# MoE token gather: one shared pass for the main and side slots of a paired turn, with one-hot storage, PSUM layout, evacuation and semaphore counts to match

A Trainium2 kernel in raw Bass, reviewed for correctness before it was run.

## The reference

~~~python
import jax
import jax.numpy as jnp
from jax import lax
import numpy as np
D_MODEL = 1024
BATCH = 1
SEQ = 256
DEPTH = 2
GRID_W = 64
CTX_LEN = 256
CHUNK = 128
ROWS_PER_CHUNK = CHUNK // GRID_W
A_GROUPS = 4
A_DIM = 128
A_WIDTH = A_GROUPS * A_DIM
B_HEADS = 4
B_DIM = 128
B_WIDTH = B_HEADS * B_DIM
MIX_WIDTH = A_WIDTH + B_WIDTH
REC_HEADS = 8
REC_DK = 128
REC_DV = 128
REC_WIDTH = REC_HEADS * REC_DV
SCAN_CHUNK = 64
D_FF = 2816
N_EXPERTS = 8
TOP_K = 2
D_EXPERT = 3584
EPS = 1e-6
F_FLOOR = 1e-30
kernel_name = 'hybrid_fourier_gmlp_hgrn2_moe_dit'
def rmsnorm(x, gain):
    xf = x.astype(jnp.float32)
    y = xf * lax.rsqrt(jnp.mean(xf * xf, axis=-1, keepdims=True) + EPS)
    return (y * gain.astype(jnp.float32)).astype(x.dtype)
def ada_mod(cond, w, b):
    m = jax.nn.silu(cond) @ w + b
    return jnp.split(m[..., None, :], 6, axis=-1)
def modulate(h, shift, scale):
    return h * (1.0 + scale) + shift
def even_mixer(h, w_in, gmlp_w, gmlp_b, w_out, n_chunks):
    bsz, t, _ = h.shape
    p = h @ w_in
    a = p[..., :A_WIDTH].reshape(bsz, t, A_GROUPS, A_DIM)
    uv = jax.nn.gelu(p[..., A_WIDTH:], approximate=False).reshape(bsz, t, 2, B_HEADS, B_DIM)
    u, v = uv[:, :, 0], uv[:, :, 1]
    ya = jnp.real(jnp.fft.fft2(a.astype(jnp.float32), axes=(1, 3), norm='ortho'))
    vf = v.astype(jnp.float32)
    vn = (vf - jnp.mean(vf, axis=-1, keepdims=True)) * lax.rsqrt(jnp.var(vf, axis=-1, keepdims=True) + EPS)
    vn = vn.reshape(bsz, n_chunks, CHUNK, B_HEADS, B_DIM)
    z = jnp.einsum('hts,bnshc->bnthc', gmlp_w.astype(jnp.float32), vn) + gmlp_b.astype(jnp.float32).T[:, :, None]
    yb = u.astype(jnp.float32) * z.reshape(bsz, t, B_HEADS, B_DIM)
    y = jnp.concatenate([ya.reshape(bsz, t, A_WIDTH), yb.reshape(bsz, t, B_WIDTH)], axis=-1)
    return y.astype(h.dtype) @ w_out
def split_heads(a):
    return a.reshape(a.shape[0], a.shape[1], REC_HEADS, -1)
def hgrn_gates(z, lb):
    lb = lb.reshape(REC_HEADS, REC_DK)
    f = lb + (1.0 - lb) * jax.nn.sigmoid(z)
    log_f = jnp.log(jnp.maximum(f, F_FLOOR))
    k = (1.0 - lb) * jax.nn.sigmoid(-z)
    return k, log_f
def rec_query_gate(p):
    q = jax.nn.silu(split_heads(p[..., :REC_WIDTH].astype(jnp.float32))) * REC_DK ** -0.5
    g = p[..., REC_WIDTH:2 * REC_WIDTH]
    return q, g
def rec_state_inputs(p_state, lb_fwd, lb_bwd):
    zf, zb, i = [split_heads(a.astype(jnp.float32)) for a in jnp.split(p_state, 3, axis=-1)]
    return i, hgrn_gates(zf, lb_fwd), hgrn_gates(zb, lb_bwd)
def gla_scan(q, k, v, log_f, s0):
    bsz, t, nh, _ = q.shape
    nc = t // SCAN_CHUNK
    def chunks(a):
        return a.reshape(bsz, nc, SCAN_CHUNK, nh, a.shape[-1]).transpose(1, 0, 3, 2, 4)
    lower = jnp.tril(jnp.ones((SCAN_CHUNK, SCAN_CHUNK), dtype=bool))[:, :, None]
    def step(s, blk):
        qc, kc, vc, gc = blk
        b = jnp.cumsum(gc, axis=2)
        diff = b[:, :, :, None, :] - b[:, :, None, :, :]
        decay = jnp.where(lower, jnp.exp(jnp.where(lower, diff, 0.0)), 0.0)
        scores = jnp.einsum('bhtd,bhsd,bhtsd->bhts', qc, kc, decay)
        o = scores @ vc + jnp.einsum('bhtd,bhde->bhte', qc * jnp.exp(b), s)
        b_end = b[:, :, -1:, :]
        s_new = jnp.exp(b_end[:, :, 0, :, None]) * s + jnp.einsum('bhsd,bhse->bhde', kc * jnp.exp(b_end - b), vc)
        return s_new, o
    s_fin, o = lax.scan(step, s0, (chunks(q), chunks(k), chunks(v), chunks(log_f)))
    return o.transpose(1, 0, 3, 2, 4).reshape(bsz, t, nh, -1), s_fin
def gla_final_state(k, v, log_f):
    b = jnp.cumsum(log_f, axis=1)
    return jnp.einsum('bthd,bthe->bhde', k * jnp.exp(b[:, -1:] - b), v)
def flip(a):
    return jnp.flip(a, axis=1)
def bidir_scan(q, i, fwd, bwd, s_fwd, s_bwd):
    o_f, sf_out = gla_scan(q, fwd[0], i, fwd[1], s_fwd)
    o_b, sb_out = gla_scan(flip(q), flip(bwd[0]), flip(i), flip(bwd[1]), s_bwd)
    return o_f + flip(o_b), sf_out, sb_out
def rec_output(o, g, gain, w_out, dtype):
    bsz, t = o.shape[:2]
    y = rmsnorm(o, gain.reshape(REC_HEADS, REC_DV)) * jax.nn.silu(split_heads(g.astype(jnp.float32)))
    return y.reshape(bsz, t, REC_WIDTH).astype(dtype) @ w_out
def swiglu(h, w1, w3, w2):
    return (jax.nn.silu(h @ w1) * (h @ w3)) @ w2
def moe_swiglu(h, router_w, w1, w3, w2):
    logits = (h @ router_w).astype(jnp.float32)
    top_v, top_i = lax.top_k(logits, TOP_K)
    top_p = jax.nn.softmax(top_v, axis=-1)
    comb = jnp.sum(jax.nn.one_hot(top_i, N_EXPERTS, dtype=jnp.float32) * top_p[..., None], axis=-2).astype(h.dtype)
    y = jnp.zeros_like(h)
    for e in range(N_EXPERTS):
        y = y + comb[..., e:e + 1] * swiglu(h, w1[e], w3[e], w2[e])
    return y
def setup_inputs(seed: int = 0) -> dict:
    key = jax.random.key(seed)
    ks = jax.random.split(key, 24)
    n_even = (DEPTH + 1) // 2
    n_odd = DEPTH // 2
    def nrm(k, shape, scale):
        return jax.random.normal(k, shape, jnp.float32) * scale
    def gain(k, shape, noise=0.02):
        return 1.0 + nrm(k, shape, noise)
    return {
        'x': nrm(ks[0], (BATCH, SEQ, D_MODEL), 1.0),
        'c': nrm(ks[1], (BATCH, D_MODEL), 1.0),
        'ctx': nrm(ks[2], (BATCH, CTX_LEN, D_MODEL), 1.0),
        'c_ctx': nrm(ks[3], (D_MODEL,), 1.0),
        'w_ada': nrm(ks[4], (DEPTH, D_MODEL, 6 * D_MODEL), 0.5 * D_MODEL ** -0.5),
        'b_ada': nrm(ks[5], (DEPTH, 6 * D_MODEL), 0.02),
        'norm_mix': gain(ks[6], (DEPTH, D_MODEL)),
        'norm_ffn': gain(ks[7], (DEPTH, D_MODEL)),
        'norm_out': gain(ks[8], (D_MODEL,)),
        'w_in_even': nrm(ks[9], (n_even, D_MODEL, A_WIDTH + 2 * B_WIDTH), D_MODEL ** -0.5),
        'gmlp_w': nrm(ks[10], (n_even, B_HEADS, CHUNK, CHUNK), 0.5 * CHUNK ** -0.5),
        'gmlp_b': gain(ks[11], (n_even, B_HEADS, CHUNK)),
        'w_out_even': nrm(ks[12], (n_even, MIX_WIDTH, D_MODEL), MIX_WIDTH ** -0.5),
        'w_in_odd': nrm(ks[13], (n_odd, D_MODEL, 5 * REC_WIDTH), D_MODEL ** -0.5),
        'rec_lb': gain(ks[14], (n_odd, 2, REC_WIDTH), 0.1),
        'rec_norm': gain(ks[15], (n_odd, REC_WIDTH)),
        'w_out_odd': nrm(ks[16], (n_odd, REC_WIDTH, D_MODEL), REC_WIDTH ** -0.5),
        'ffn_w1': nrm(ks[17], (n_even, D_MODEL, D_FF), D_MODEL ** -0.5),
        'ffn_w3': nrm(ks[18], (n_even, D_MODEL, D_FF), D_MODEL ** -0.5),
        'ffn_w2': nrm(ks[19], (n_even, D_FF, D_MODEL), D_FF ** -0.5),
        'router_w': nrm(ks[20], (n_odd, D_MODEL, N_EXPERTS), D_MODEL ** -0.5),
        'moe_w1': nrm(ks[21], (n_odd, N_EXPERTS, D_MODEL, D_EXPERT), D_MODEL ** -0.5),
        'moe_w3': nrm(ks[22], (n_odd, N_EXPERTS, D_MODEL, D_EXPERT), D_MODEL ** -0.5),
        'moe_w2': nrm(ks[23], (n_odd, N_EXPERTS, D_EXPERT, D_MODEL), D_EXPERT ** -0.5),
    }
def reference(x, c, ctx, c_ctx, w_ada, b_ada, norm_mix, norm_ffn, norm_out,
              w_in_even, gmlp_w, gmlp_b, w_out_even,
              w_in_odd, rec_lb, rec_norm, w_out_odd,
              ffn_w1, ffn_w3, ffn_w2, router_w, moe_w1, moe_w3, moe_w2):
    bsz, n_lat, _ = x.shape
    rows = n_lat // GRID_W
    lat_chunks = rows // ROWS_PER_CHUNK
    ctx_chunks = ctx.shape[1] // CHUNK
    lb_soft = jax.nn.softmax(rec_lb.astype(jnp.float32), axis=0)
    lower_bounds = jnp.clip(jnp.cumsum(lb_soft, axis=0) - lb_soft[:1], 0.0, 1.0)
    zero_state = jnp.zeros((bsz, REC_HEADS, REC_DK, REC_DV), jnp.float32)
    xc = ctx
    for layer in range(DEPTH):
        last = layer == DEPTH - 1
        j = layer // 2
        sh_m, sc_m, g_m, sh_f, sc_f, g_f = ada_mod(c, w_ada[layer], b_ada[layer])
        sh_mc, sc_mc, g_mc, sh_fc, sc_fc, g_fc = ada_mod(c_ctx, w_ada[layer], b_ada[layer])
        h = modulate(rmsnorm(x, norm_mix[layer]), sh_m, sc_m)
        if layer % 2 == 0:
            y = even_mixer(h, w_in_even[j], gmlp_w[j], gmlp_b[j], w_out_even[j], lat_chunks)
            if not last:
                hc = modulate(rmsnorm(xc, norm_mix[layer]), sh_mc, sc_mc)
                xc = xc + g_mc * even_mixer(hc, w_in_even[j], gmlp_w[j], gmlp_b[j], w_out_even[j], ctx_chunks)
            x = x + g_m * y
        else:
            lb_f, lb_b = lower_bounds[j, 0], lower_bounds[j, 1]
            w_in = w_in_odd[j]
            hc = modulate(rmsnorm(xc, norm_mix[layer]), sh_mc, sc_mc)
            if last:
                ic, fwc, bwc = rec_state_inputs(hc @ w_in[:, 2 * REC_WIDTH:], lb_f, lb_b)
                s_f = gla_final_state(fwc[0], ic, fwc[1])
                s_b = gla_final_state(flip(bwc[0]), flip(ic), flip(bwc[1]))
            else:
                pc = hc @ w_in
                qc, gc = rec_query_gate(pc)
                ic, fwc, bwc = rec_state_inputs(pc[..., 2 * REC_WIDTH:], lb_f, lb_b)
                oc, s_f, s_b = bidir_scan(qc, ic, fwc, bwc, zero_state, zero_state)
                xc = xc + g_mc * rec_output(oc, gc, rec_norm[j], w_out_odd[j], xc.dtype)
            p = h @ w_in
            q, g = rec_query_gate(p)
            i, fw, bw = rec_state_inputs(p[..., 2 * REC_WIDTH:], lb_f, lb_b)
            o, _, _ = bidir_scan(q, i, fw, bw, s_f, s_b)
            x = x + g_m * rec_output(o, g, rec_norm[j], w_out_odd[j], x.dtype)
        hf = modulate(rmsnorm(x, norm_ffn[layer]), sh_f, sc_f)
        if layer % 2 == 0:
            x = x + g_f * swiglu(hf, ffn_w1[j], ffn_w3[j], ffn_w2[j])
            if not last:
                hfc = modulate(rmsnorm(xc, norm_ffn[layer]), sh_fc, sc_fc)
                xc = xc + g_fc * swiglu(hfc, ffn_w1[j], ffn_w3[j], ffn_w2[j])
        else:
            x = x + g_f * moe_swiglu(hf, router_w[j], moe_w1[j], moe_w3[j], moe_w2[j])
            if not last:
                hfc = modulate(rmsnorm(xc, norm_ffn[layer]), sh_fc, sc_fc)
                xc = xc + g_fc * moe_swiglu(hfc, router_w[j], moe_w1[j], moe_w3[j], moe_w2[j])
    return rmsnorm(x, norm_out)
_drawn_inputs = setup_inputs
def setup_inputs(seed=0):
    import zlib
    import numpy as np
    out = dict(_drawn_inputs(seed))
    spreads = {}
    factors = {'ctx': 8.0,
     'c_ctx': 8.0,
     'norm_mix': 6.547,
     'norm_ffn': 10.754,
     'norm_out': 9.193,
     'gmlp_b': 6.526,
     'rec_norm': 25.106}
    for name, (base, spread) in spreads.items():
        noise = np.random.default_rng([zlib.crc32(name.encode()), seed]).standard_normal(out[name].shape)
        drawn = base * np.exp(spread * noise) if base else spread * noise
        out[name] = jnp.asarray(drawn.astype(out[name].dtype))
    for name, factor in factors.items():
        out[name] = (out[name] * factor).astype(out[name].dtype)
    return out
~~~

## The kernel before

This version passed the check below.

Parts that the change does not touch are left out, as marked.

~~~python
from contextlib import ExitStack
import numpy as np
import concourse.bass as bass
from concourse import mybir
F32 = mybir.dt.float32
F32R = mybir.dt.float32r
U8 = mybir.dt.uint8
U32 = mybir.dt.uint32
I32 = mybir.dt.int32
ALU = mybir.AluOpType
ACT = mybir.ActivationFunctionType
AX = mybir.AxisListType
P = 128
D = 1024
KT = D // P
N_LAT = 256
N_CTX = 256
NT = N_LAT + N_CTX
TT = NT // P
LT = N_LAT // P
A_G = 4
B_H = 4
HEADS = 8
HG = 2
NG = HEADS // HG
G_UNITS = 10
OUT_SLOT = 4
R_W = HEADS * P
D_FF = 2816
N_EXP = 8
D_EXP = 3584
EPS = 1e-6
F_FLOOR = 1e-30
LN_NONE = -100.0
BANK = 512
UNIT = 1024
R = 6
LEAD = 5
FF_COLS = 256
FF_IT = D_FF // FF_COLS
FF_HALF = [(0, 6), (6, FF_IT - 6)]
HID_AHEAD = [{f: (f,) for f in range(4, 12)}, {4: (4,), 5: (5,), 6: (6, 7, 8, 9)}]
CB = D_EXP // BANK
EXP_KT = D_EXP // P
UP_UNITS = CB * 8
EXP_UNITS = UP_UNITS + EXP_KT
U_IN_EVEN = 0
U_OUT_EVEN = U_IN_EVEN + 12
U_FFN = U_OUT_EVEN + 8
U_IN_ODD = U_FFN + FF_IT * 6
U_OUT_ODD = U_IN_ODD + 40
U_MOE = U_OUT_ODD + 8
C_ID, C_ONE, C_IOTA, C_TRI, C_SEL = 0, 128, 256, 384, 512
C_RES = 520
A_THIRDS = 6
A_COLS = 2048
A_SLOTS = 3
A_FFN = {}
# ... lines 59 to 61 left out
A_PE = 4 * KT
A_ACC = A_SLOTS - 1
DFT_CS, DFT_CT, DFT_ST = 0, 256, 768
Y_EVEN, Y_ODD = N_LAT // 2 + 1, N_LAT // 2 - 1
C_DFT = 1280
LEVELS = [1, 2, 4, 8, 16, 32, 64]
C_MASK = len(LEVELS) * P
V_C, V_CC, V_NMIX, V_NFFN, V_NOUT, V_LB, V_RNORM, V_ROWS = 0, 8, 16, 32, 48, 56, 72, 80
SH_M, SC_M, G_M, SH_F, SC_F, G_F = range(6)
ARENA = 14336
X_ROWS = 0
M_A, M_U, M_V, M_ACS, M_GW, M_DFT, M_TMP = 0, 2048, 4096, 6144, 10240, 10752, 12032
MASK_F = 4096
VEC_ROWS, B_ROWS = 12544, 12672
FIRST_INV = 12288
STATS = 13056
GB_ROW = 13312
ADA_ROW = 13824
A_SLOT_AT = [(4096, 9728), (6144, 8192), (6144, 8192), (8192, 10240), (8192, 10240), (8192, 10240)]
NORM_ORDER = [range(KT), (0, 1, 2, 3, 5, 6, 7, 4), (4, 5, 6, 7, 0, 1, 2, 3), range(KT)]
NORM_BANK = [3, 3, 4, 4, 3]
NORM_XC = [None, 0, 0, 4096]
RESID_AT = [0, 0, 16, 24, 32]
NORM_AT = [6144, 8192, 8192, 8192, 8192]
F_HID, F_SIL = 0, 6144
G_LAT = HG * N_LAT
R_KF, R_T, R_KB, R_LF, R_LB, R_V, R_Q, R_G = (G_LAT * k for k in (0, 2, 4, 6, 8, 10, 12, 13))
R_SET = 14 * G_LAT
X_ACC, X_HID, X_SIL, X_Y, X_OUT = 0, 2048, 2560, 3072, 4096
SLOTS = 128
HALF = SLOTS // 2
X_SQ, X_XG = 0, 2048
X_G, X_SPR, X_YS, X_HS, X_SS = 4096, 4608, 5120, 5632, 5888
M_RING = 14
M_SPACE = 6144
QUART = SLOTS // 4
KINDS = "MPSQS"
M_COL = {0: 0, 1: 2, 3: 1}
S_COL = {1: 4, 2: 3, 3: 6, 4: 5, 5: 7}
Q_TURN = KINDS.index("Q")
S_BANK = {"S": 0, "P": 7, "Q": 7}
CAPS = [SLOTS, SLOTS + QUART, SLOTS, HALF, HALF, HALF, QUART, HALF]
FIXED = len(KINDS)
M_TURNS = sum(k != "S" for k in KINDS)
S_TURNS = sum(k != "M" for k in KINDS)
N_OVER = 5
COL_OVER = N_EXP
NO_COL = N_EXP + N_OVER
T_LOOP, T_OVER, T_EXPERT = 0, 1, 2
LEVELS2 = 2 * N_EXP
W_KEY, W_SORT, W_ORD, W_CNT, W_CAP, W_SEL, W_PRE, W_PICK, W_OVER, W_TMP, W_LEFT, W_COMB = (
    X_YS + k for k in (0, 8, 16, 32, 40, 56, 72, 96, 160, 240, 400, 432))
def m_index(tau):
    return sum(k != "S" for k in KINDS[:tau])
def s_index(tau):
    return sum(k != "M" for k in KINDS[:tau])
def steps_of(kind):
    return {"M": [("m", 0), ("m", 1)], "S": [("s", 0), ("s", 1)],
            "Q": [("m", 0), ("m", 1), ("s", 0), ("s", 1)], "P": [("m", 0), ("m", 1), ("s", 0), ("s", 1)]}[kind]
def adds_before(tau):
    return sum(len(steps_of(k)) for k in KINDS[:tau])
def tally(n, per, k):
    if isinstance(n, tuple):
        return n[0] * per + (n[1] * per + k)
    return n * per + k
def unit_order():
    units = []
    for tau, kind in enumerate(KINDS + "S"):
        for v in range(0, EXP_UNITS, 4):
            for part in {"M": "m", "S": "s", "Q": "bs", "P": "ms"}[kind]:
                units += [(tau, part, v + k) for k in range(4)]
    return units
UNITS = unit_order()
M_AT = {(tau, v): n for n, (tau, part, v) in enumerate(UNITS) if part != "s"}
S_AT = {(tau, v): n for n, (tau, part, v) in enumerate(UNITS) if part == "s"}
M_ORDER = [M_AT[tau, v] for tau in range(FIXED) if KINDS[tau] != "S" for v in range(EXP_UNITS)]
def splits_by(tau, v):
    if KINDS[tau] != "S":
        ahead = v + LEAD + 1
        if KINDS[tau] in "QP":
            ahead = min(ahead, 4 * (v // 4 + 2))
        if (KINDS + "S")[tau + 1] == "S":
            ahead = min(ahead, EXP_UNITS)
        return U_MOE + m_index(tau) * EXP_UNITS + ahead
    ahead = max(0, v + LEAD + 1 - EXP_UNITS) if (KINDS + "S")[tau + 1] != "S" else 0
    return U_MOE + m_index(tau) * EXP_UNITS + ahead
def constants():
# ... lines 149 to 172 left out
def build(nc, x, c, ctx_in, c_ctx, w_ada, b_ada, norm_mix, norm_ffn, norm_out, w_in_even, gmlp_wt, gmlp_b,
# ... lines 174 to 176 left out
    with es:
        def sb(name, shape, dt=F32):
            return es.enter_context(nc.sbuf_tensor(name, shape, dt))
        def sem(name):
            return es.enter_context(nc.semaphore(name))
# ... lines 182 to 197 left out
        lb = sb("lb", [P, 16])
        lb1 = sb("lb1", [P, 16])
        lnlb = sb("lnlb", [P, 16])
        eps = sb("eps", [P, 1])
        junk = sb("junk", [P, 1])
        scratch = sb("scratch", [P, A_COLS])
        rt32 = sb("rt32", [P, KT * N_EXP])
        rt_hi = sb("rt_hi", [P, KT * N_EXP], F32R)
        rt_lo = sb("rt_lo", [P, KT * N_EXP], F32R)
        route = sb("route", [P, LT, 64])
        idx = sb("idx", [P, LT, 8], U32)
        rank = sb("rank", [P, LT, NO_COL + 1])
        comb = sb("comb", [P, LT, NO_COL + 1])
        trips = sb("trips", [P, T_EXPERT + NO_COL], I32)
        cnt = sb("cnt", [P, T_EXPERT + NO_COL])
        onehot = sb("onehot", [P, LT, SLOTS], F32R)
        spread = sb("spread", [P, N_LAT], F32R)
        cw = sb("cw", [P, LT])
        cslot = sb("cslot", [P, 1])
        onehot_s = sb("onehot_s", [P, LT, SLOTS], F32R)
        cw_s = sb("cw_s", [P, 2 * LT])
        cslot_s = sb("cslot_s", [P, 2])
        y_hi = sb("y_hi", [P, BANK], F32R)
        y_lo = sb("y_lo", [P, BANK], F32R)
        ps = es.enter_context(nc.psum_tensor("ps", [P, 8, BANK], F32))
        ident = con[:, C_ID:C_ID + P]
        ones = con[:, C_ONE:C_ONE + P]
        iota = con[:, C_IOTA:C_IOTA + P]
        tri = con[:, C_TRI:C_TRI + P]
        def ar(at, n):
            return arena[:, at:at + n]
        gate_bias = ar(GB_ROW, B_H * P)
        stats = ar(STATS, 96).rearrange("p (k s) -> p k s", s=6)
        mv = ar(STATS + 96, 32).rearrange("p (k s) -> p k s", s=2)
        rs = ar(STATS + 128, 16)
# ... lines 233 to 306 left out
            return scratch[:, :] if a == 2 else ar((4096, 10240, None, None, None, 6144, 8192, 4096)[a], A_COLS)
        def square_at(i):
            return ar(X_ROWS + i * NT, NT)
        def ada_slot(a):
            if a < KT:
                return first_slot(a)
            at = A_SLOT_AT[a // KT]
            return scratch[:, :] if ada_place(a) == A_ACC else ar(at[ada_place(a)], A_COLS)
        def moe_slot(n):
            k = n % M_RING
            return raw[:, k, :] if k < R else ar(M_SPACE + (k - R) * UNIT, UNIT)
        def moe_seen(n):
            k = n % M_RING
            earlier = len(range(k, U_MOE, R)) if k < R else 1
            return moe_in[k], 16 * (earlier + n // M_RING + 1)
        hidden_s = scratch[:, 0:EXP_KT * HALF]
        def base(g):
            return g % 2 * R_SET
        def lat(at):
            return ar(at, G_LAT).rearrange("p (h t) -> p h t", h=HG)
        def ctx(at):
            return lat(at + G_LAT)
        def by_head(at):
            return ar(at, 2 * G_LAT).rearrange("p (s h t) -> p h s t", s=2, h=HG)
        turned = scratch[:, 0:2 * G_LAT]
        logits = scratch[0:N_EXP, 0:N_LAT]
        eye = onehot[:, 0, :]
        def tokens(t, kt, n=1):
            return xT[:, kt:kt + n, N_LAT + t * P:N_LAT + (t + 1) * P]
        def gate_temp(g, d):
            return scratch[:, 2 * G_LAT:4 * G_LAT] if d == 1 else ar(base(g) + R_T, 2 * G_LAT)
# ... lines 338 to 506 left out
        def _(pe):
# ... lines 508 to 642 left out
            u = U_OUT_EVEN
            def out_even(n, kk, k, blk, hi, lo):
                a, b, kt = kk * BANK + n * P, kk * BANK + (n + 1) * P, 2 * k + kk
                return three(ps[:, 4 * blk + n, :], hi[:, a:b], lo[:, a:b], hh(kt), hl(kt), kt == 0, kt == KT - 1)
# ... lines 647 to 962 left out
            pe.wait_ge(lg_out, 2)
            pe.matmul(ps[:, 1, 0:8], tri, route[:, 0, 32:40], start=True, stop=True)
            pe.matmul(ps[:, 1, 8:16], tri, route[:, 1, 32:40], start=True, stop=False)
            pe.matmul(ps[:, 1, 8:16], ones, route[:, 0, 32:40], start=False, stop=True)
            pe.matmul(ps[:, 1, 16:24], ones, route[:, 0, 32:40], start=True, stop=False)
            pe.matmul(ps[:, 1, 16:24], ones, route[:, 1, 32:40], start=False, stop=True).then_inc(rk_mm, 1)
            def gather_m(m):
                pe.wait_ge(oh_rdy, tally(m, 1, 1))
                for kt in range(KT):
                    for t in range(LT):
                        i = pe.matmul(ps[:, kt // 4, kt % 4 * P:(kt % 4 + 1) * P],
                                      tokens(t, kt)[:, 0, :], onehot[:, t, :].bitcast(F32),
                                      start=(t == 0), stop=(t == LT - 1))
                    if kt % 4 == 3:
                        i.then_inc(ga_mm, 1)
            def gather_s(s, bank):
                pe.wait_ge(sx_oh, tally(s, 1, 1))
                for kt in range(KT):
                    for t in range(LT):
                        i = pe.matmul(ps[:, bank, kt * HALF:(kt + 1) * HALF],
                                      tokens(t, kt)[:, 0, :],
                                      onehot_s[:, t, 0:HALF].bitcast(F32), start=(t == 0), stop=(t == LT - 1))
                i.then_inc(sx_ga, 1)
            def turn_m(m, cb, adds):
                pe.wait_ge(eu_hid, tally(m, CB, cb + 1))
                if cb == 0:
                    pe.wait_ge(acc_rdy, tally(adds, 2, 1))
                else:
                    pe.wait_ge(et_lo, tally(m, CB, cb))
                for q in range(4):
                    i = pe.transpose(ps[:, 6, q * P:(q + 1) * P], ar(X_HID + q * P, P), ident)
# ... lines 994 to 1053 left out
            def moe_turn(kind, tau, m, s, prev, adds, nxt):
# ... lines 1055 to 1080 left out
                if has_m:
                    pe.wait_ge(ga_lo, 2 * m + 1)
                def x_unit(v):
                    pe.wait_ge(*moe_seen(M_AT[tau, v]))
                    return moe_slot(M_AT[tau, v])
                if has_s:
                    pe.wait_ge(sx_g, tally(s, 1, 1))
                for cb in range(CB):
                    if cb >= 2 and has_m:
# ... lines 1090 to 1092 left out
                    for w in range(2):
# ... lines 1094 to 1096 left out
                        if has_m:
                            bank = (cb % 2, 2)[w] if both else 2 * (cb % 2) + w
                            for k in range(4):
                                if v == 0 and k == 2:
                                    pe.wait_ge(ga_lo, 2 * m + 2)
                                hi, lo = m_unit(v + k)
                                for kk in range(2):
# ... lines 1104 to 1148 left out
                    if cb == 2 and has_m:
                        spread_of(onehot, cw).then_inc(sp_mm, 1)
                    if cb == 2 and kind == "S":
                        spread_of(onehot_s, cw_s).then_inc(sx_sp, 1)
                    if cb == 3 and both:
                        pe.wait_ge(sp_rdy, m + 1)
                        if quart:
                            spread_strips(0).then_inc(qx_sp, 1)
                        else:
                            spread_of(onehot_s, cw_s).then_inc(sx_sp, 1)
                    if cb == 4 and quart:
                        pe.wait_ge(qx_spr, 1)
# ... lines 1161 to 1168 left out
                for cb in range(CB):
# ... lines 1170 to 1190 left out
                    elif has_s:
                        for kt in range(4 * cb, 4 * cb + 4):
                            src = s_unit(UP_UNITS + kt)
                            for j in range(2):
                                i = pe.matmul(ps[64 * j:64 * j + 64, 7 if both else 4, :],
                                              hidden_s[:, kt * HALF:(kt + 1) * HALF], src[:, j * BANK:(j + 1) * BANK],
                                              start=(kt == 0), stop=(kt == EXP_KT - 1), skip_group_check=True)
                            i.then_inc(s_used, 1)
                    if cb == 0:
                        if has_m:
                            turn_m(m, CB - 1, done)
                        if has_s:
                            turn_s(s, CB - 1, 3 if both else 6, done)
                    if cb == 2:
                        next_kind, next_m, next_s = nxt
                        if next_kind != "S":
                            gather_m(next_m)
                        if next_kind != "M":
                            gather_s(next_s, S_BANK[next_kind])
            pe.wait_ge(tk_out, 4)
            warm(3, 1)
            gather_m(0)
            prev = (None, None, None)
            for tau, kind in enumerate(KINDS):
                m, s = m_index(tau), s_index(tau)
                moe_turn(kind, tau, m, s, prev, adds_before(tau - 1) // 2 if tau else 0,
                         ((KINDS + "S")[tau + 1], m_index(tau + 1), s_index(tau + 1)))
                prev = (kind, m, s)
            pe.wait_ge(routed, 1)
            n_loop = pe.value_load(trips[0:1, T_LOOP:T_LOOP + 1], min_val=1, max_val=1 + N_OVER)
            last = adds_before(FIXED - 1) // 2
            with pe.Fori(0, n_loop) as i:
                moe_turn("S", (i, FIXED), None, (i, S_TURNS), ("S", None, (i, S_TURNS - 1)), (i, last),
                         ("S", None, (i, S_TURNS + 1)))
# ... lines 1225 to 1261 left out
        def _(act):
            split = [0]
            def hi(o):
                if o < U_MOE:
                    act.wait_ge(raw_in[slot(o)], 16 * fills(o))
# ... lines 1267 to 1270 left out
                if o >= R:
                    act.wait_ge(pe_used, o - R + 1)
                act.activation(w_hi[:, o % R, :], src, ACT.Copy).then_inc(hi_done, 1)
            def split_to(n):
                while split[0] < n:
                    hi(split[0])
                    split[0] += 1
            def ada_top(t, bank):
                act.wait_ge(ada_used, KT * t + 4)
                act.wait_ge(ada_sel, t)
                act.activation(ar(ADA_ROW, BANK), ps[:, bank, :], ACT.Copy).then_inc(ada_half, 1)
            def square(n, i, width):
                if i >= 2:
# ... lines 1284 to 1305 left out
            def first_hi():
                for kt in range(KT):
                    act.wait_ge(h32_done, kt + 1)
                    act.activation(hh(kt), ar(X_ROWS + kt * NT, NT), ACT.Copy).then_inc(hhi_done, 1)
                    if kt in (1, 4, 6):
                        split_to(split[0] + 1)
# ... lines 1312 to 1318 left out
            for kt in range(KT):
                act.wait_ge(x_tr, kt + 1)
                act.activation(xT[:, kt, :], ps[:, (1 + kt) % 8, :], ACT.Copy).then_inc(x_out, 1)
            act.wait_ge(x_out, 8)
            act.activation(junk[:, :], eps[:, :], ACT.Ln)
# ... lines 1324 to 1331 left out
            act.wait_ge(ada_used, KT)
            act.activation(ar(ADA_ROW, BANK), ps[:, 1, :], ACT.Copy).then_inc(ada_row, 1)
            first_hi()
            split_to(U_IN_EVEN + 4 + LEAD)
# ... lines 1336 to 1348 left out
            for n in range(8):
# ... lines 1350 to 1352 left out
                act.activation(acs[:, 2 * tp:2 * tp + 2, g, :], ps[:, n, :].rearrange("p (t c) -> p t c", t=2),
                               ACT.Copy).then_inc(dft_out, 1)
            def y_high(h):
                act.wait_ge(y32_done, h + 1)
                act.activation(hh(h), ar(M_TMP + h % 2 * NT, NT), ACT.Copy).then_inc(yhi_done, 1)
            for g in range(4):
                act.wait_ge(y_mm, g + 1)
                act.activation(ar(M_A + g * NT, NT), ps[:, g, :], ACT.Copy).then_inc(dft_out, 1)
                if g:
                    y_high(g - 1)
# ... lines 1363 to 1368 left out
            def hidden_hi(f, slot_free=0):
                if slot_free:
                    act.wait_ge(pe_used, slot_free)
                act.activation(s_hi[:, f % 6 * NT:(f % 6 + 1) * NT], ar(F_HID + f * NT, NT), ACT.Copy).then_inc(hidhi, 1)
            u = U_FFN
            for half, (first, count) in enumerate(FF_HALF):
                for it in range(first, first + count):
# ... lines 1376 to 1379 left out
                    if it in (5, 9):
# ... lines 1381 to 1383 left out
                        act.wait_ge(ada_sel, t)
                        act.activation(ar(ADA_ROW, BANK), ps[:, 4 * ((it + 1) % 2) + 3, :], ACT.Copy).then_inc(ada_row, 1)
                    u += 4
                    split_to(u + LEAD)
# ... lines 1388 to 1403 left out
            def gate_out(p, d):
# ... lines 1405 to 1407 left out
                act.activation(by_head(base(p) + (R_LF, R_LB)[d]),
                               ps[:, 2 * d:2 * d + 2, :].rearrange("p h (s t) -> p h s t", s=2),
                               ACT.Copy).then_inc(z_out, 1)
            def gate_soft(p):
                for d in range(2):
# ... lines 1413 to 1425 left out
            def turned_copy(g, d):
                act.wait_ge(c_tr, 2 * g + d + 1)
                if g > 0:
                    act.wait_ge(st_mm, g)
                act.activation(turned[:, d * BANK:(d + 1) * BANK], ps[:, 4, :], ACT.Copy).then_inc(c_cp, 1)
            def states_copy(g):
                act.wait_ge(st_mm, g + 1)
# ... lines 1433 to 1442 left out
            for g in range(-1, NG + 1):
                p, rec, end, proj, late = g + 1, 0 <= g < NG, g > 0, g < NG - 1, int(g == NG - 1)
                for k in range(G_UNITS):
# ... lines 1446 to 1469 left out
                    if k == 5 + late and end:
                        for h in range(HG):
                            n = (g - 1) * HG + h
                            act.wait_ge(r32_done, n + 1)
                            act.activation(s_hi[:, n * N_LAT:(n + 1) * N_LAT],
                                           lat(base(g - 1) + R_T)[:, h, :], ACT.Copy).then_inc(rhi_done, 1)
                    if k == 6 and rec:
                        states_copy(g)
                    if k == 6 and proj:
                        act.wait_ge(pe_used, U_IN_ODD + G_UNITS * p + 6)
                        act.activation(ar(base(p) + R_V, TT * HG * P), ps[:, 0:2, :], ACT.Copy).then_inc(v_rdy, 1)
                    if k == (6 if p else 5) and proj:
                        gate_soft(p)
# ... lines 1483 to 1488 left out
                    split_to(high_parts(g, k))
            act.wait_ge(rt_in, 16)
            act.activation(rt_hi[:, :], rt32[:, :], ACT.Copy).then_inc(rt_hid, 1)
            act.activation(eye, ident, ACT.Copy).then_inc(rt_hid, 1)
            split_to(U_MOE + LEAD - 1)
            norm(3, N_LAT, 1, SH_F, 1)
            for n, (t, kq) in enumerate(((0, 0), (1, 0), (0, 1), (1, 1))):
                act.wait_ge(tk_mm, n + 1)
                act.activation(tokens(t, 4 * kq, 4), ps[:, 4 + 2 * t + kq, :].rearrange("p (k c) -> p k c", k=4),
                               ACT.Copy).then_inc(tk_out, 1)
            act.wait_ge(rt_dif, 1)
            act.activation(route[:, :, 50:51], route[:, :, 50:51], ACT.Exp).then_inc(rt_exp, 1)
            def gather_hi(m):
                for half in range(2):
                    act.wait_ge(ga_mm, tally(m, 2, half + 1))
                    act.activation(s_hi[:, 2048 + half * BANK:2048 + (half + 1) * BANK], ps[:, half, :],
                                   ACT.Copy).then_inc(ga_hi, 1)
            def gathered_s(s, bank):
                act.wait_ge(sx_ga, tally(s, 1, 1))
                act.activation(ar(X_G, KT * HALF), ps[:, bank, :], ACT.Copy).then_inc(sx_g, 1)
            def out_hi(m):
                act.wait_ge(ey32, tally(m, 1, 1))
                for half in range(2):
                    act.activation(y_parts(half)[0], ar(X_Y + half * BANK, BANK), ACT.Copy).then_inc(ey_hi, 1)
            def turned_hi(m, cb):
                act.wait_ge(et_mm, tally(m, CB, cb + 1))
                act.activation(h_hi[:, cb * BANK:(cb + 1) * BANK], ps[:, 6, :], ACT.Copy).then_inc(et_hi, 1)
            def turned_s(s, cb, bank, quart):
                act.wait_ge(sx_mm, tally(s, CB, cb + 1))
                dst = hidden_s[:, cb * 4 * HALF:(cb + 1) * 4 * HALF]
                if quart:
                    dst = dst.rearrange("p (j q c) -> p q j c", j=4, q=2)
                    out_of = ps[:, bank, 0:256].rearrange("p (q j c) -> p q j c", q=2, j=4)
                else:
                    dst = dst.rearrange("p (j q c) -> p q j c", j=2, q=2)
                    out_of = ps[:, bank, 0:256].rearrange("p (q j c) -> p q j c", q=2, j=2)
                act.activation(dst, out_of, ACT.Copy).then_inc(sx_t, 1)
            def moe_turn(kind, tau, m, s, prev, nxt):
                has_m, has_s, both, quart = kind != "S", kind != "M", kind in ("Q", "P"), kind == "Q"
                prev_kind, prev_m, prev_s = prev
                for v in range(EXP_UNITS):
# ... lines 1530 to 1544 left out
                                act.activation(ar(X_SS, 256).rearrange("p (q c) -> p q c", q=2), gate,
                                               ACT.Silu).then_inc(sx_silu, 1)
                            else:
                                gate = ps[:, 3 if both else 2 * (cb % 2), 0:256]
                                act.activation(ar(X_SS, 256), gate, ACT.Silu).then_inc(sx_silu, 1)
                    if v % 8 == 4 and 12 <= v <= UP_UNITS + 4:
                        cb = v // 8 - 1
                        if has_m:
                            turned_hi(m, cb)
                        if has_s:
                            turned_s(s, cb, (5, 3)[cb == CB - 1] if both else 6, quart)
                    if isinstance(tau, int) and both:
                        split_to(min(splits_by(tau, v), U_MOE + len(M_ORDER)))
                    if v == UP_UNITS + 12:
                        next_kind, next_m, next_s = nxt
                        if next_kind != "S":
                            gather_hi(next_m)
                        if next_kind != "M":
                            gathered_s(next_s, S_BANK[next_kind])
            gather_hi(0)
            prev = (None, None, None)
            for tau, kind in enumerate(KINDS):
                m, s = m_index(tau), s_index(tau)
                moe_turn(kind, tau, m, s, prev, ((KINDS + "S")[tau + 1], m_index(tau + 1), s_index(tau + 1)))
                prev = (kind, m, s)
            act.wait_ge(routed, 1)
            n_loop = act.value_load(trips[0:1, T_LOOP:T_LOOP + 1], min_val=1, max_val=1 + N_OVER)
            with act.Fori(0, n_loop) as i:
                moe_turn("S", (i, FIXED), None, (i, S_TURNS), ("S", None, (i, S_TURNS - 1)),
                         ("S", None, (i, S_TURNS + 1)))
            def fin_square(kt):
                act.wait_ge(resid, RESID_AT[4] + kt + 1)
                act.activation(ar(X_SQ + kt * N_LAT, N_LAT), xT[:, kt, 0:N_LAT], ACT.Square).then_inc(fin_sq, 1)
            act.activation(lnlb[:, 2 * LT:2 * LT + 1], eps[:, :], ACT.Sqrt)
# ... lines 1579 to 1593 left out
        def _(dve):
            split = [0]
            seq = [0]
            def link(ins):
                seq[0] += 1
                ins.then_inc(dve_seq, 1)
                dve.wait_ge(dve_seq, seq[0])
            def lo(o):
                src = raw[:, slot(o), :] if o < U_MOE else moe_slot(M_ORDER[o - U_MOE])
                dve.wait_ge(hi_done, o + 1)
                dve.tensor_tensor(w_lo[:, o % R, :], src, w_hi[:, o % R, :].bitcast(F32),
                                  ALU.subtract).then_inc(lo_done, 1)
            def split_to(n):
                while split[0] < n:
# ... lines 1608 to 1634 left out
            def first_norm():
                def lo_h(kt):
                    dve.wait_ge(hhi_done, kt + 1)
                    dve.tensor_tensor(hl(kt), ar(X_ROWS + kt * NT, NT), hh(kt).bitcast(F32),
                                      ALU.subtract).then_inc(h_done, 1)
                dve.wait_ge(coef_rdy, 1)
                for kt in range(KT):
# ... lines 1642 to 1692 left out
            lbv = vT[:, V_LB:V_LB + 16]
            dve.tensor_tensor(lb[:, :], lbv, lbv, ALU.subtract).then_inc(lb_dif, 1)
            dve.wait_ge(lb_exp, 1)
            link(dve.reciprocal(lb1[:, :], lb[:, :]))
# ... lines 1697 to 1728 left out
            for k in range(16):
                vt = ar(M_V + k * P, P)
                dve.tensor_scalar(vt, vt, mv[:, k, 0:1], rs[:, k:k + 1], ALU.subtract, ALU.mult).then_inc(ln_done, 1)
            def y_low(g):
                dve.wait_ge(yhi_done, g + 1)
                dve.tensor_tensor(hl(g), ar(M_TMP + g % 2 * NT, NT), hh(g).bitcast(F32),
                                  ALU.subtract).then_inc(ylo_done, 1)
            def y_whole(g):
                dve.wait_ge(dft_out, 8 + g + 1)
# ... lines 1738 to 1750 left out
            for h in range(4):
# ... lines 1752 to 1759 left out
                dve.tensor_tensor(hl(4 + h), ar(M_TMP + h % 2 * NT, NT), hh(4 + h).bitcast(F32),
                                  ALU.subtract).then_inc(ylo_done, 1)
            split_to(U_OUT_EVEN + 4 + LEAD)
            dve.wait_ge(pe_used, U_OUT_EVEN + 4)
# ... lines 1764 to 1777 left out
            def hidden_lo(f, tile):
                dve.wait_ge(hidhi, tile + 1)
                sl = slice(f % 6 * NT, (f % 6 + 1) * NT)
                dve.tensor_tensor(s_lo[:, sl], ar(F_HID + f * NT, NT), s_hi[:, sl].bitcast(F32),
                                  ALU.subtract).then_inc(hidlo, 1)
            u = U_FFN
            for half, (first, count) in enumerate(FF_HALF):
# ... lines 1785 to 1826 left out
            def gate_logs(p, d):
# ... lines 1828 to 1832 left out
                dve.wait_ge(soft_out, 2 * p + d + 1)
                dve.scalar_tensor_tensor(lfl, lfl, 0.0, gate_temp(p, d), ALU.min, ALU.subtract).then_inc(s_log, 1)
            def gate_floor(p, d):
                dve.wait_ge(f_exp, 2 * p + d + 1)
# ... lines 1837 to 1894 left out
            for g in range(-1, NG + 1):
                p, rec, end, proj, late = g + 1, 0 <= g < NG, g > 0, g < NG - 1, int(g == NG - 1)
                for k in range(G_UNITS):
# ... lines 1898 to 1920 left out
                    if k == 5 + late and end:
                        for h in range(HG):
                            n = (g - 1) * HG + h
                            dve.wait_ge(rhi_done, n + 1)
                            dve.tensor_tensor(s_lo[:, n * N_LAT:(n + 1) * N_LAT], lat(base(g - 1) + R_T)[:, h, :],
                                              s_hi[:, n * N_LAT:(n + 1) * N_LAT].bitcast(F32),
                                              ALU.subtract).then_inc(rlo_done, 1)
                    for d in range(2):
                        if k == (5 if p else 3 + d) and proj:
# ... lines 1930 to 1943 left out
            dve.wait_ge(rt_hid, 1)
            dve.tensor_tensor(rt_lo[:, :], rt32[:, :], rt_hi[:, :].bitcast(F32), ALU.subtract).then_inc(rt_rdy, 1)
            split_to(U_MOE + LEAD - 1)
            norm_coef(1, V_NFFN, SC_F)
# ... lines 1948 to 1961 left out
            link(dve.tensor_copy(route[:, :, 16:18], idx[:, :, 0:2]))
            dve.tensor_tensor(route[:, :, 50:51], route[:, :, 9:10], route[:, :, 8:9], ALU.subtract).then_inc(rt_dif, 1)
            for t in range(LT):
                for k in range(2):
# ... lines 1966 to 2045 left out
            def route_over():
                both = [LT, 2, N_EXP]
                left, weights = (ar(k, LT * LEVELS2).rearrange("p (t x) -> p t x", t=LT) for k in (W_LEFT, W_COMB))
                link(dve.tensor_tensor(left.rearrange("p t (l c) -> p t l c", l=2),
                                       rank[:, :, 0:N_EXP].unsqueeze(2).broadcast_to([P] + both),
                                       by_level(W_CAP).unsqueeze(1).broadcast_to([P] + both), ALU.subtract))
                link(dve.tensor_copy(weights.rearrange("p t (l c) -> p t l c", l=2),
                                     comb[:, :, 0:N_EXP].unsqueeze(2).broadcast_to([P] + both)))
                for full, part in ((rank, left), (comb, weights)):
                    link(dve.tensor_tensor(each_over, pick_over.unsqueeze(1).broadcast_to([P, LT, N_OVER, LEVELS2]),
                                           part.unsqueeze(2).broadcast_to([P, LT, N_OVER, LEVELS2]), ALU.mult))
                    link(dve.tensor_reduce(full[:, :, COL_OVER:NO_COL].unsqueeze(3), each_over, AX.X, ALU.add))
            def gather_lo(m):
                for half in range(2):
                    part = slice(2048 + half * BANK, 2048 + (half + 1) * BANK)
                    dve.wait_ge(ga_hi, tally(m, 2, half + 1))
                    dve.tensor_tensor(s_lo[:, part], ps[:, half, :], s_hi[:, part].bitcast(F32),
                                      ALU.subtract).then_inc(ga_lo, 1)
            def one_hots(col):
                for t in range(LT):
                    dve.tensor_scalar(onehot[:, t, :], iota, rank[:, t, bass.ds(col, 1)] if not isinstance(col, int)
                                      else rank[:, t, col:col + 1], None, ALU.is_equal)
                src = comb[:, :, bass.ds(col, 1)] if not isinstance(col, int) else comb[:, :, col:col + 1]
                dve.tensor_copy(cw[:, :].unsqueeze(2), src).then_inc(oh_rdy, 1)
            def one_hots_s(col, first):
                for t in range(LT):
                    dst = onehot_s[:, t, :].rearrange("p (j c) -> p j c", j=2)
                    dve.tensor_scalar(dst, iota[:, 0:HALF].unsqueeze(1).broadcast_to([P, 2, HALF]), float(first),
                                      rank[:, t, bass.ds(col, 1)] if not isinstance(col, int)
                                      else rank[:, t, col:col + 1], ALU.add, ALU.is_equal)
                src = comb[:, :, bass.ds(col, 1)] if not isinstance(col, int) else comb[:, :, col:col + 1]
                dve.tensor_copy(cw_s[:, 0:LT].unsqueeze(2), src).then_inc(sx_oh, 1)
            def one_hots_q(m_col, s_col):
                for q, (col, first) in enumerate(((m_col, SLOTS), (s_col, 0))):
                    for t in range(LT):
                        dve.tensor_scalar(onehot_s[:, t, q * QUART:(q + 1) * QUART], iota[:, 0:QUART], float(first),
                                          rank[:, t, col:col + 1], ALU.add, ALU.is_equal)
                    i = dve.tensor_copy(cw_s[:, q * LT:(q + 1) * LT].unsqueeze(2), comb[:, :, col:col + 1])
                i.then_inc(sx_oh, 1)
            dve.wait_ge(tk_mm, 4)
            one_hots(0)
# ... lines 2087 to 2103 left out
            def out_lo(m, half):
                yh, yl = y_parts(half)
                dve.wait_ge(ey_hi, tally(m, 2, half + 1))
                dve.tensor_tensor(yl, ar(X_Y + half * BANK, BANK), yh.bitcast(F32), ALU.subtract).then_inc(ey_lo, 1)
            def out_add(what, n, half, adds):
                if what == "m":
# ... lines 2110 to 2115 left out
            def turned_lo(m, cb):
                dve.wait_ge(et_hi, tally(m, CB, cb + 1))
                dve.tensor_tensor(h_lo[:, cb * BANK:(cb + 1) * BANK], ps[:, 6, :],
                                  h_hi[:, cb * BANK:(cb + 1) * BANK].bitcast(F32), ALU.subtract).then_inc(et_lo, 1)
            def moe_turn(kind, tau, m, s, prev, adds, nxt, m_col, s_col):
                has_m, has_s, both, quart = kind != "S", kind != "M", kind in ("Q", "P"), kind == "Q"
# ... lines 2122 to 2227 left out
_INS = ["x", "c", "ctx", "c_ctx", "w_ada", "b_ada", "norm_mix", "norm_ffn", "norm_out", "w_in_even", "gmlp_w",
# ... lines 2229 to 2234 left out
def kernel(**inputs):
# ... lines 2236 to 2239 left out
    for name in _INS:
# ... lines 2241 to 2245 left out
        args.append(nc.dram_tensor(f"in_{name}", a.shape, mybir.dt.from_np(a.dtype), kind="ExternalInput").ap())
    for name, a in zip(("cst", "msk"), constants()):
        arrays[name] = a
        args.append(nc.dram_tensor(name, a.shape, mybir.dt.from_np(a.dtype), kind="ExternalInput").ap())
    args.append(nc.dram_tensor("out", (1, N_LAT, D), F32, kind="ExternalOutput").ap())
# ... lines 2251 to 2253 left out
~~~

## The change

In a paired turn (P or Q), the 128 main slots and the 64 side slots gather from the same tokens. The two one-hot tables are therefore placed side by side in `onehots`, and one set of matmuls with 192 moving columns replaces two sets. The result fills 384 columns of each of banks 0 to 3. ACT and DVE split the main columns into high and low parts as before, ACT then copies the side columns to `X_G`, and `alone` renumbers the waits on `sx_ga` for turns that still gather side slots by themselves.

~~~diff
--- before.py
+++ after.py
@@ -98,9 +98,9 @@
 KINDS = "MPSQS"
 M_COL = {0: 0, 1: 2, 3: 1}
 S_COL = {1: 4, 2: 3, 3: 6, 4: 5, 5: 7}
 Q_TURN = KINDS.index("Q")
-S_BANK = {"S": 0, "P": 7, "Q": 7}
+BOTH = SLOTS + SLOTS // 2
 CAPS = [SLOTS, SLOTS + QUART, SLOTS, HALF, HALF, HALF, QUART, HALF]
 FIXED = len(KINDS)
 M_TURNS = sum(k != "S" for k in KINDS)
 S_TURNS = sum(k != "M" for k in KINDS)
@@ -123,8 +123,13 @@
 def tally(n, per, k):
     if isinstance(n, tuple):
         return n[0] * per + (n[1] * per + k)
     return n * per + k
+def alone(s):
+    pairs = sum(k in "PQ" for k in KINDS)
+    if isinstance(s, tuple):
+        return s[0] + (s[1] + 1 - pairs)
+    return s + 1 - sum(k in "PQ" for k in KINDS.replace("M", "")[:s])
 def unit_order():
     units = []
     for tau, kind in enumerate(KINDS + "S"):
         for v in range(0, EXP_UNITS, 4):
@@ -209,13 +214,13 @@
         rank = sb("rank", [P, LT, NO_COL + 1])
         comb = sb("comb", [P, LT, NO_COL + 1])
         trips = sb("trips", [P, T_EXPERT + NO_COL], I32)
         cnt = sb("cnt", [P, T_EXPERT + NO_COL])
-        onehot = sb("onehot", [P, LT, SLOTS], F32R)
+        onehots = sb("onehots", [P, LT, 2 * SLOTS], F32R)
+        onehot, onehot_s = onehots[:, :, 0:SLOTS], onehots[:, :, SLOTS:]
         spread = sb("spread", [P, N_LAT], F32R)
         cw = sb("cw", [P, LT])
         cslot = sb("cslot", [P, 1])
-        onehot_s = sb("onehot_s", [P, LT, SLOTS], F32R)
         cw_s = sb("cw_s", [P, 2 * LT])
         cslot_s = sb("cslot_s", [P, 2])
         y_hi = sb("y_hi", [P, BANK], F32R)
         y_lo = sb("y_lo", [P, BANK], F32R)
@@ -318,8 +323,14 @@
         def moe_seen(n):
             k = n % M_RING
             earlier = len(range(k, U_MOE, R)) if k < R else 1
             return moe_in[k], 16 * (earlier + n // M_RING + 1)
+        def both_rows(a, b):
+            return ps[:, a:b, 0:2 * BOTH].rearrange("p b (k c) -> p b k c", k=2)
+        def gathered(m, half):
+            if m == 0:
+                return ps[:, half, :].rearrange("p (k c) -> p k c", k=4)
+            return both_rows(2 * half, 2 * half + 2)[:, :, :, 0:SLOTS]
         hidden_s = scratch[:, 0:EXP_KT * HALF]
         def base(g):
             return g % 2 * R_SET
         def lat(at):
@@ -974,8 +985,18 @@
                                       tokens(t, kt)[:, 0, :], onehot[:, t, :].bitcast(F32),
                                       start=(t == 0), stop=(t == LT - 1))
                     if kt % 4 == 3:
                         i.then_inc(ga_mm, 1)
+            def gather_both(m, s):
+                pe.wait_ge(oh_rdy, m + 1)
+                pe.wait_ge(sx_oh, s + 1)
+                for kt in range(KT):
+                    for t in range(LT):
+                        i = pe.matmul(ps[:, kt // 2, kt % 2 * BOTH:(kt % 2 + 1) * BOTH],
+                                      tokens(t, kt)[:, 0, :], onehots[:, t, 0:BOTH].bitcast(F32),
+                                      start=(t == 0), stop=(t == LT - 1))
+                    if kt % 4 == 3:
+                        i.then_inc(ga_mm, 1)
             def gather_s(s, bank):
                 pe.wait_ge(sx_oh, tally(s, 1, 1))
                 for kt in range(KT):
                     for t in range(LT):
@@ -1202,12 +1223,12 @@
                         if has_s:
                             turn_s(s, CB - 1, 3 if both else 6, done)
                     if cb == 2:
                         next_kind, next_m, next_s = nxt
-                        if next_kind != "S":
-                            gather_m(next_m)
-                        if next_kind != "M":
-                            gather_s(next_s, S_BANK[next_kind])
+                        if next_kind == "S":
+                            gather_s(next_s, 0)
+                        else:
+                            gather_both(next_m, next_s)
             pe.wait_ge(tk_out, 4)
             warm(3, 1)
             gather_m(0)
             prev = (None, None, None)
@@ -1500,12 +1521,18 @@
             act.activation(route[:, :, 50:51], route[:, :, 50:51], ACT.Exp).then_inc(rt_exp, 1)
             def gather_hi(m):
                 for half in range(2):
                     act.wait_ge(ga_mm, tally(m, 2, half + 1))
-                    act.activation(s_hi[:, 2048 + half * BANK:2048 + (half + 1) * BANK], ps[:, half, :],
+                    dst = s_hi[:, 2048 + half * BANK:2048 + (half + 1) * BANK]
+                    act.activation(dst.rearrange("p (k c) -> p k c", k=4) if m == 0 else
+                                   dst.rearrange("p (b k c) -> p b k c", b=2, k=2), gathered(m, half),
                                    ACT.Copy).then_inc(ga_hi, 1)
+            def gathered_both(m):
+                act.wait_ge(ga_lo, 2 * m + 2)
+                act.activation(ar(X_G, KT * HALF).rearrange("p (b k c) -> p b k c", b=4, k=2),
+                               both_rows(0, 4)[:, :, :, SLOTS:], ACT.Copy).then_inc(sx_g, 1)
             def gathered_s(s, bank):
-                act.wait_ge(sx_ga, tally(s, 1, 1))
+                act.wait_ge(sx_ga, alone(s))
                 act.activation(ar(X_G, KT * HALF), ps[:, bank, :], ACT.Copy).then_inc(sx_g, 1)
             def out_hi(m):
                 act.wait_ge(ey32, tally(m, 1, 1))
                 for half in range(2):
@@ -1556,12 +1583,13 @@
                     if isinstance(tau, int) and both:
                         split_to(min(splits_by(tau, v), U_MOE + len(M_ORDER)))
                     if v == UP_UNITS + 12:
                         next_kind, next_m, next_s = nxt
-                        if next_kind != "S":
+                        if next_kind == "S":
+                            gathered_s(next_s, 0)
+                        else:
                             gather_hi(next_m)
-                        if next_kind != "M":
-                            gathered_s(next_s, S_BANK[next_kind])
+                            gathered_both(next_m)
             gather_hi(0)
             prev = (None, None, None)
             for tau, kind in enumerate(KINDS):
                 m, s = m_index(tau), s_index(tau)
@@ -2057,11 +2085,15 @@
                     link(dve.tensor_reduce(full[:, :, COL_OVER:NO_COL].unsqueeze(3), each_over, AX.X, ALU.add))
             def gather_lo(m):
                 for half in range(2):
                     part = slice(2048 + half * BANK, 2048 + (half + 1) * BANK)
+                    lo, hi = s_lo[:, part], s_hi[:, part].bitcast(F32)
+                    if m:
+                        lo, hi = (x.rearrange("p (b k c) -> p b k c", b=2, k=2) for x in (lo, hi))
+                    else:
+                        lo, hi = (x.rearrange("p (k c) -> p k c", k=4) for x in (lo, hi))
                     dve.wait_ge(ga_hi, tally(m, 2, half + 1))
-                    dve.tensor_tensor(s_lo[:, part], ps[:, half, :], s_hi[:, part].bitcast(F32),
-                                      ALU.subtract).then_inc(ga_lo, 1)
+                    dve.tensor_tensor(lo, gathered(m, half), hi, ALU.subtract).then_inc(ga_lo, 1)
             def one_hots(col):
                 for t in range(LT):
                     dve.tensor_scalar(onehot[:, t, :], iota, rank[:, t, bass.ds(col, 1)] if not isinstance(col, int)
                                       else rank[:, t, col:col + 1], None, ALU.is_equal)
~~~

## The check

The check is the build for the chip, then a run in the instruction-level simulator with its race detector on. The run must end, and the outputs must be finite and agree with the reference within bounds. The ways it can end:

A. it passes
B. a data race: two accesses to the same memory (SBUF, PSUM or DRAM) that nothing orders, a PSUM bank conflict among them
C. a semaphore race: a wait that different increments can meet, or an increment or clear that is not ordered with a wait and can change what the wait sees
D. deadlock or hang: instructions wait on each other for ever, whether the build finds the cycle, the simulator stops, or the run times out
E. NaN or inf turns up in an output or on the way
F. wrong values: finite, but they differ from the reference by more than the check allows
G. a read of memory that was never written or still holds another tile's data, or an access out of bounds
H. the build refuses the kernel: no space, an operand or instruction that the hardware rules do not allow, or a check of the builder such as low-precision accumulation
I. the chip stops the program with an error

## The review, before the run

**PSUM banks 0–3, entry.** `gather_both` runs only when the next kind is P or Q. With `KINDS = "MPSQS"`, the current turn is then M (tau 0) or S (tau 2), never a paired one.
- In the M turn the up loop uses banks `2 * (cb % 2) + w`. PE has already passed `turn_m(m, CB - 1, done)`, which waits for `eu_hid` at `CB`, so the reads of cb 5 (banks 2, 3) and cb 6 (banks 0, 1) are over.
- The S turn should have the same cover through `turn_s(s, CB - 1, ...)`; its body is not shown. Its transposes use bank 6 and its down product bank 4.
- The paired use of bank 3 by `turn_s` cannot coincide with this gather.

**PSUM banks 0–3, during evacuation.** `ga_mm` rises at kt 3 (banks 0, 1 complete) and kt 7 (banks 2, 3 complete).
- ACT reads half 0 while PE writes half 1, in different banks. DVE reads half 0 while ACT reads half 1, again in different banks.
- The side copy spans all four banks and could meet DVE in one of them. The Trainium skill's PSUM page counts two engines reading one bank and quadrant as a collision. `act.wait_ge(ga_lo, 2 * m + 2)` removes that overlap.

**PSUM banks 0–3, exit.** The old wait on `ga_lo` at `2 * m + 1` alone would no longer free bank 0, since side columns sit there too. PE also executes `pe.wait_ge(sx_g, tally(s, 1, 1))` before the up loop. `gathered_both` raises `sx_g` after both ACT and DVE have finished reading.

**Accumulation.** Each 192-column group closes before the next `start` in its bank. A later start clears flags, not the finished data. Columns 0–383 lie within 512.

**Counts.**
- `ga_mm`: 2 per main turn, so 2, 4, 6, as `tally(m, 2, half + 1)` expects.
- `sx_g`: still one per side turn.
- `sx_ga`: now raised only for turns 2 and 4, the first loop turn, and each loop iteration. `alone(1)=1`, `alone(3)=2`, `alone(4)=3`, and `(i, 5)` gives `i + 4`. All match.

**Layouts.** kt = 4·half + 2·b + k in `gathered`, and kt = 2·b + k for `X_G`. Both agree with the `kt // 2`, `kt % 2 * BOTH` writes. m = 0 keeps its old four-by-128 form, as does `gather_m(0)`. Patterns have at most three free dimensions, which `by_head` and `route_over` already use.

**One-hot storage.** `onehots[:, t, 0:BOTH]` covers 128 main columns and the first 64 side columns. `one_hots_s` writes 128 side columns and `one_hots_q` writes 2 × 32, so nothing unwritten is read. Total size is unchanged. `onehot` and `onehot_s` become access patterns instead of tensors, and the visible uses index them, which patterns support, or pass them to `spread_of`.

**WAR on `X_G` and `s_hi`.** PE's reads in the previous up loop precede `gather_both` in PE order, and ACT waits for `ga_mm` before writing. This is as strong as the old `sx_ga` wait.

**Numerics.** The same fp32 one-hot products are taken in the same token order.

**Least trusted place.** ACT now stops in the middle of a turn until DVE finishes `gather_lo`. At v = `UP_UNITS + 12` = 68 in turn 0, `splits_by` allows splits to unit 74. The split for an unpaired turn must precede this point, since nothing visible after it splits. A DVE `gather_lo` at the same v needs nothing later from ACT. If it stood behind a split for v = 72 (unit 78) or behind the turn's output copy, ACT and DVE would wait on each other. The DVE call site is not shown. Elsewhere the two engines use matching step numbers (`k == 5 + late and end`), and the change deliberately adds this wait, so the cycle is unlikely. The same reservation covers any unseen wait on `sx_ga`: DVE's reuse of `onehot_s` is more naturally guarded by the spread semaphores, which come after the gather.

Chances: A 79%, B 5%, C 1%, D 8%, E 1%, F 2%, G 1%, H 3%, I 0%.

Forecast: A

## The result

The version passed the check. It also gave the right result on a Trainium2 chip.

## An earlier try

An earlier version of this change failed with a data race:

~~~text
PsumBankConflict: PSUM bank conflict (core 0): Activation READ(ps) and the earlier DVE READ(ps) both use PSUM bank 0, partitions 0-31, and nothing orders them: the earlier instruction is DVE instruction #872 and engine Activation is only synchronized with DVE instructions through #865. Two engines may not access one 2048-byte PSUM bank within the same 32-partition quadrant at the same time, reads included and whether or not their bytes overlap (here partitions 0-127 on DVE and 0-127 on Activation): the bank is one single-ported RAM per partition and the hardware does not arbitrate. On trn2 the NEFF runs to completion and NRT reports TRAINIUM_NC_ERROR_TYPE_PSUM_COLLISION (NRT_EXEC_COMPLETED_WITH_ERR, code 1004), a colliding read can return corrupted data and a colliding Activation or DVE write is mostly dropped; measured for every pairing of a PE write, an Activation read or write and a DVE read or write in one block, clean across quadrants and across banks. Order the two with a semaphore wait, or put them on different banks. (neuron-cc's scheduler fences such pairs, in a pass concourse does not run; Tile serializes the accesses to each PSUM bank.)
[cut]
~~~

From that version to this one:

~~~diff
--- before.py
+++ after.py
@@ -1521,19 +1521,19 @@
             act.activation(route[:, :, 50:51], route[:, :, 50:51], ACT.Exp).then_inc(rt_exp, 1)
             def gather_hi(m):
                 for half in range(2):
                     act.wait_ge(ga_mm, tally(m, 2, half + 1))
                     dst = s_hi[:, 2048 + half * BANK:2048 + (half + 1) * BANK]
                     act.activation(dst.rearrange("p (k c) -> p k c", k=4) if m == 0 else
                                    dst.rearrange("p (b k c) -> p b k c", b=2, k=2), gathered(m, half),
                                    ACT.Copy).then_inc(ga_hi, 1)
             def gathered_both(m):
-                act.wait_ge(ga_mm, 2 * m + 2)
+                act.wait_ge(ga_lo, 2 * m + 2)
                 act.activation(ar(X_G, KT * HALF).rearrange("p (b k c) -> p b k c", b=4, k=2),
                                both_rows(0, 4)[:, :, :, SLOTS:], ACT.Copy).then_inc(sx_g, 1)
             def gathered_s(s, bank):
                 act.wait_ge(sx_ga, alone(s))
                 act.activation(ar(X_G, KT * HALF), ps[:, bank, :], ACT.Copy).then_inc(sx_g, 1)
             def out_hi(m):
                 act.wait_ge(ey32, tally(m, 1, 1))
                 for half in range(2):
                     act.activation(y_parts(half)[0], ar(X_Y + half * BANK, BANK), ACT.Copy).then_inc(ey_hi, 1)
~~~

## Why

The decisive place is the evacuation of banks 0 to 3 for a paired turn, which happens during the turn before it. `gather_both` puts main and side columns of two k-tiles in one bank: 2 × 192 = 384 of 512 columns. Three accesses then meet there. ACT reads the main columns in `gather_hi`, DVE reads them in `gather_lo`, and ACT reads the side columns of all four banks through `both_rows(0, 4)[:, :, :, SLOTS:]`.

The earlier try had `act.wait_ge(ga_mm, 2 * m + 2)` before that last read. This shows only that PE has finished. It says nothing of DVE, and the checker stopped on "Activation READ(ps) and the earlier DVE READ(ps) both use PSUM bank 0". The columns are disjoint and both accesses are reads, and the message says neither matters. Before the change the side columns of a paired turn sat in bank 7, so this pair could not meet.

The passing version differs in that one line: `act.wait_ge(ga_lo, 2 * m + 2)`. `gather_lo` raises `ga_lo` once per half, so for m = 1 the value 4, and for m = 2 the value 6, means that both DVE subtractions of that turn are over. A wait for `2 * m + 1` would cover banks 0 and 1 only, leaving half 1 in banks 2 and 3 exposed (not run). ACT's own main reads precede the side copy in ACT's order.

The other direction is PE reusing the banks. `pe.wait_ge(ga_lo, 2 * m + 1)` alone would let PE write bank 0 while ACT still reads side columns from it. `pe.wait_ge(sx_g, tally(s, 1, 1))` stands before the up loop, and `gathered_both` raises `sx_g` only after its wait on `ga_lo`. So this wait covers both readers of all four banks.

The first two banks of the gather can be read while PE writes the last two, because `ga_mm` rises at kt 3 and kt 7, and each half owns two whole banks. Had a half ended inside a bank, ACT's read could have met PE's writes there (not run).

The semaphore counts moved too. `gather_both` does not raise `sx_ga`, so a wait by side-turn number would ask for too much. With "MPSQS", `alone` gives 1 and 2 for side turns 1 and 3, 3 for the first loop turn, and i + 4 for the gather made in loop trip i. The increments are one each for those gathers, in that order. Leaving `tally(s, 1, 1)` would make ACT wait for 2 at side turn 1, where only one increment had been made (not run).

The values hold because both layouts follow the writes. PE uses bank `kt // 2` and half `kt % 2`; `gathered` and the side copy walk (b, k) in the same order. The gather for m = 0 keeps its old layout on PE, ACT and DVE alike.

The new ACT wait on DVE could have closed a cycle if DVE's `gather_lo` stood behind something ACT does later. The DVE call site is left out above, so the text does not show why there is none; the completed runs show that none occurred. The evidence also does not say how many trips the final loop took: `n_loop` is read at run time between 1 and `1 + N_OVER`.

## On a chip

A right result on a Trainium2 chip is reported for this version, so little is left open for these inputs; other routings, with other values of `n_loop`, are not shown. The Trainium skill's page "PSUM — Partial Sum Buffer" says that colliding reads can return wrong data near the edge of the overlap even without an error, so the safety of these two reads rests on the wait on `ga_lo` in the code rather than on a chip run alone.

## The review in hindsight

The forecast was right. The deciding step was the one on evacuation: "The side copy spans all four banks and could meet DVE in one of them", closed by `act.wait_ge(ga_lo, 2 * m + 2)`. That is the conflict the earlier try failed on, and the line that cured it. The review also found the matching exit condition, that the wait at `2 * m + 1` alone no longer frees bank 0 and that the wait on `sx_g` covers it.

The counts for `sx_ga`, worked out with numbers, hold for every fixed turn and for the loop.

The place named as least trusted was the cost of that same line: ACT now waits for DVE in the middle of a turn. The doubt was fair, because the order in DVE's turn is left out above. The run did not deadlock.

## What to carry to other kernels

When results that used separate PSUM banks are packed into shared ones, list every engine that reads or writes each bank and check that each pair of accesses from different engines is ordered by a semaphore, two reads of disjoint columns included. A wait that shows the producer has finished does not order two readers. Check as well that the next writer waits for every reader, and renumber the waits of any semaphore that some turns no longer raise.
